# A change to a kernel

A Trainium2 kernel in raw Bass. Each change is traced through the code before it is run; then its result is given, and at the end why.

## The inputs

From the reference program:

~~~python
D_MODEL = 1024
BATCH = 1
SEQ = 512
DEPTH = 1
DEC_BATCH = 8
DEC_SEQ = 1
PAST_LEN = 4096
PAGE_SIZE = 128
D_MIX = D_MODEL
D_REC = D_MIX // 2
D_CONV = D_MIX - D_REC
REC_HEADS = 8
REC_HEAD_DIM = D_REC // REC_HEADS
REC_CONV_W = 4
RG_C = 8.0
CONF_CONV_W = 31
N_MEM = 256
XA_HEADS = 4
XA_HEAD_DIM = D_MODEL // XA_HEADS
N_EXPERTS = 64
TOP_K = 8
N_GROUPS = 8
TOPK_GROUPS = 4
D_EXPERT = D_MODEL // 4
D_SHARED = D_EXPERT
ROUTED_SCALE = 2.5
EXPERT_BLOCK = 128
LN_EPS = 1e-5
ALPHA = (2 * DEPTH) ** 0.25
BETA = (8 * DEPTH) ** -0.25
kernel_name = 'hymba_griffin_conformer_moe_decoder_step'
~~~

The reference program's inputs, by name, type and shape:

~~~text
x_prompt: float32 [1, 512, 1024]
x_sample: float32 [8, 1, 1024]
mem_prompt: float32 [1, 256, 1024]
state_rglru_h: float32 [1, 8, 512]
state_rglru_conv: float32 [1, 8, 3, 512]
state_dwconv: float32 [1, 8, 30, 512]
cache_mem_k: float32 [1, 8, 256, 4, 256]
cache_mem_v: float32 [1, 8, 256, 4, 256]
w_in: float32 [1, 1024, 2048]
b_in: float32 [1, 2048]
w_conv_a: float32 [1, 4, 512]
b_conv_a: float32 [1, 512]
w_rg_a: float32 [1, 8, 64, 64]
b_rg_a: float32 [1, 512]
w_rg_x: float32 [1, 8, 64, 64]
b_rg_x: float32 [1, 512]
rg_lambda: float32 [1, 512]
w_conv_b: float32 [1, 31, 512]
b_conv_b: float32 [1, 512]
ln_c_g: float32 [1, 512]
ln_c_b: float32 [1, 512]
w_out: float32 [1, 1024, 1024]
ln1_g: float32 [1, 1024]
ln1_b: float32 [1, 1024]
w_q: float32 [1, 1024, 1024]
w_k: float32 [1, 1024, 1024]
w_v: float32 [1, 1024, 1024]
w_o: float32 [1, 1024, 1024]
ln2_g: float32 [1, 1024]
ln2_b: float32 [1, 1024]
w_router: float32 [1, 1024, 64]
router_bias: float32 [1, 64]
w1_e: float32 [1, 64, 1024, 256]
w3_e: float32 [1, 64, 1024, 256]
w2_e: float32 [1, 64, 256, 1024]
w1_s: float32 [1, 1024, 256]
w3_s: float32 [1, 1024, 256]
w2_s: float32 [1, 256, 1024]
ln3_g: float32 [1, 1024]
ln3_b: float32 [1, 1024]
~~~

## The kernel

This version passes the check below. Parts that the changes do not touch are left out, as marked.

~~~python
from contextlib import ExitStack
import math
import concourse.bass as bass
from concourse import mybir
ALU = mybir.AluOpType
ACT = mybir.ActivationFunctionType
AX = mybir.AxisListType
F32 = mybir.dt.float32
I32 = mybir.dt.int32
U32 = mybir.dt.uint32
BF16 = mybir.dt.bfloat16
P = 128
D = 1024
KC = D // P
SEQ, NS = 512, 8
T = SEQ + NS
HALF = T // 2
RC = 4
TT = 5
N_MEM, XH, XD = 256, 4, 256
E, FE, TOPK = 64, 256, 8
WA, WB = 4, 31
ALPHA = 2.0 ** 0.25
EPS = 1e-5
RG_C = 8.0
ROUTED_SCALE = 2.5
CAP = 112
NROW = T * TOPK
FAR = 8192.0
ROUNDS = (T + CAP - 1) // CAP
NB = 8
PAR_SPEC = [("b_in", 16), ("w_conv_a", 16), ("b_conv_a", 4), ("b_rg_a", 4), ("b_rg_x", 4), ("rg_lambda", 4),
            ("b_conv_b", 4), ("ln_c_g", 4), ("ln_c_b", 4), ("ln1_g", 8), ("ln1_b", 8), ("ln2_g", 8), ("ln2_b", 8)]
PAR_AT = {}
_row = 0
for _n, _k in PAR_SPEC:
    PAR_AT[_n] = _row
    _row += _k
NPAR = _row
GROUPS = [(f"x{c}", "AV"[c % 2]) for c in range(KC)] + [("par", "V")]
GROUPS += [(f"zv{c}", "A") for c in range(RC)] + [("st", "V"), ("cb", "V")] + [(f"zs{c}", "A") for c in range(RC)]
GROUPS += [(f"zu{c}", "A") for c in range(RC)] + [(f"zg{c}", "A") for c in range(RC)]
GROUPS += [("mt0", "A"), ("mt1", "A"), ("v0", "A"), ("tails", "A")]
GROUPS += [(f"ra{c}", "A") for c in range(RC)] + [(f"ri{c}", "A") for c in range(RC)]
GROUPS += [("k0", "A"), ("cmean", "V"), ("k1", "A"), ("cvar", "A"), ("kt0", "A"), ("kt1", "A"), ("hlast", "V")]
# ... lines 46 to 54 stand in the diff
           ("rt1", "A"), ("x20", "A"), ("rtT", "A")]
GROUPS += [(f"x2{t}", "A") for t in range(1, TT)]
GROUPS += [("h3b0", "V"), ("h1a1", "A"), ("h3a1", "V"), ("h1b1", "A"), ("h3b1", "V"), ("rank", "V"), ("count", "V")]
GROUPS += [(f"so{t}", "V") for t in range(TT)]
GID = {name: g for g, (name, _) in enumerate(GROUPS)}
LAST_ORDER = [4, 0, 1, 2, 3]
PARTS = [(0, 5), (5, 8)]
POOL_ROWS = (0, 1)
PE_ROWS = [(2, 3, 4), (6, 7)]
DVE_ROWS = [(0,), (5,)]
SMALL_ROWS = [(0, 2, 3, 4), (5, 6, 7)]
PAIR = {f"so{t}": t % 3 for t in range(TT)}
POOL_CHUNKS = (3,)
A0, A1, A2, A3, A4 = 0, 4160, 8320, 12480, 16640
A_SIZE = A4 + 2080
def at_least(e, n):
    return not isinstance(e, int) or e >= n
def exists(e):
    return not isinstance(e, int) or e < E
def width(t):
    return P if t < TT - 1 else NS
def decoder_step(nc: bass.Bass, ins, outs):
    I = ins
    (o_yp, o_ys, o_hp, o_cap, o_cbp, o_mk, o_mv, o_hs, o_cas, o_cbs) = outs
    with ExitStack() as ctx:
        def sb(name, shape, dt=F32):
            return ctx.enter_context(nc.sbuf_tensor(name, shape, dt))
        def sem(name):
            return ctx.enter_context(nc.semaphore(name))
        x2_rows = nc.dram_tensor("x2_rows", [T, D], F32)
        q_rows = nc.dram_tensor("q_rows", [NS, D], F32)
        y_rows = nc.dram_tensor("y_rows", [NROW, D], F32)
        arena = sb("arena", [P, 3 * 8192])
        act_mem = sb("act_mem", [P, A_SIZE])
        kv_mem = sb("kv_mem", [P, 4096])
        mk_mem = sb("mk_mem", [P, 2048])
# ... lines 91 to 97 stand in the diff
        rstd = sb("rstd", [P, T])
        tail = sb("tail", [38, 2, 512])
        h0t = sb("h0t", [P, RC, NS])
        c8 = sb("c8", [P, 8, RC])
        eps_t = sb("eps_t", [P, 1])
        small = sb("small", [P, 44])
        psum = ctx.enter_context(nc.psum_tensor("psum", [P, 4, D], F32))
        def rows(at, k):
            return act_mem[:, at:at + k * T].rearrange("p (k t) -> p k t", k=k)
        def halves(ap):
            return ap.rearrange("p (h t) -> p h t", h=2)
        def col(name, c):
            return par[:, PAR_AT[name] + c:PAR_AT[name] + c + 1]
        xT = rows(A0, KC)
        gT, uT = rows(A1, RC), rows(A1 + RC * T, RC)
        gluT, rT = rows(A2, RC), rows(A2 + RC * T, RC)
        cT, ucT = rows(A3, RC), rows(A3 + RC * T, RC)
        thT = rows(A4, RC)
        x_tok = act_mem[:, A3:A3 + TT * D].rearrange("p (t n) -> p t n", t=TT)
        raw_par = act_mem[0:P, A1:A1 + P]
        raw_wcb = act_mem[0:P, A1 + P:A1 + 2 * P]
        cbT = act_mem[:, A4 + 960:A4 + 1920].rearrange("p (c n) -> p c n", c=RC)
        caT = act_mem[:, A4 + 1920:A4 + 1920 + 96].rearrange("p (c n) -> p c n", c=RC)
        cprod = act_mem[:, A4:A4 + 240].rearrange("p (b j) -> p b j", b=NS)
        tap_mem = kv_mem[:, 2048:4096].rearrange("p (b n) -> p b n", b=4)
        csum = act_mem[:, A4 + 240:A4 + 248]
        sq = rows(A1, KC)
        sq_c = rows(A2, RC)
        st_cb = mk_mem[0:120, 0:1024].rearrange("p (r n) -> p r n", r=2)
        st_ca = mk_mem[0:24, 1024:1536]
        st_h = mk_mem[0:NS, 1536:2048]
        mem_tok = mk_mem[:, :].rearrange("p (m n) -> p m n", m=2)
        memT = kv_mem[:, 0:2048].rearrange("p (k m) -> p k m", k=KC)
        keyT = memT
        memT_late = act_mem[:, A2 + RC * T:A2 + RC * T + KC * P].rearrange("p (k m) -> p k m", k=KC)
        v_tok = kv_mem[:, 2048:4096].rearrange("p (m n) -> p m n", m=2)
        k_tok = mem_tok
        qT = rows(A2, KC)
        prT = rows(A1, KC)
        oT = rows(A3, KC)
        probs = act_mem[:, A4:A4 + 2048].rearrange("p (b h m) -> p b h m", b=2, h=XH)
        q_s = mk_mem[0:NS, 0:1024]
        junk = mk_mem[:, 1024:1280]
        ss = mk_mem[:, 1280:1344].rearrange("p (m n) -> p m n", m=2)
        sp = mk_mem[0:32, 1344:1600]
        spread_p = act_mem[:, A4 + 1024:A4 + 1536].rearrange("p (m h q) -> p m h q", m=2, h=XH)
        o_s = q_s
        xsum = act_mem[:, A4:A4 + T].rearrange("p (k t) -> p k t", k=1)
        base = act_mem[:, A1:A1 + TT * D].rearrange("p (t n) -> p t n", t=TT)
        ys = act_mem[:, 9280:9280 + 2048].rearrange("p (b n) -> p b n", b=2)
        silu = act_mem[:, 11328:11328 + 4 * CAP].rearrange("p (b n) -> p b n", b=2)
        sh1 = rows(A3, 2)
        shT = rows(A3 + 2 * T, 2)
        onehot = act_mem[:, 14560:14560 + TT * CAP].bitcast(BF16).rearrange("p (b t s) -> p b t s", b=2, t=TT)
        hidT = act_mem[:, 15840:15840 + 4 * CAP].rearrange("p (b n) -> p b n", b=2)
        xg = [act_mem[:, 0:D], act_mem[:, D:2 * D], mk_mem[:, 0:D], mk_mem[:, D:2 * D]]
        xgT = act_mem[:, 2048:2048 + 2 * KC * CAP].rearrange("p (b k s) -> p b k s", b=2, k=KC)
        place = act_mem[:, A4:A4 + TT * E].rearrange("p (t e) -> p t e", t=TT)
        table = act_mem[:, A4 + 320:A4 + 320 + 3 * TT * E].bitcast(BF16).rearrange("p (t e c) -> p t e c", t=TT, e=E)
        picked = act_mem[:, A4 + 1280:A4 + 1280 + 2 * NB].rearrange("p (n c) -> p n c", c=2)
        idx_y = sb("idx_y", [P, NB], U32)
        idx_x = sb("idx_x", [P, NB], U32)
        over = sb("over", [P, 1], I32)
        ln3g, ln3b = kv_mem[:, 0:1024], kv_mem[:, 1024:2048]
        R = [kv_mem[:, 2048 + 320 * n:2368 + 320 * n].rearrange("p (t e) -> p t e", t=TT) for n in range(6)]
        score_t = kv_mem[0:E, 0:T]
        rbias = mk_mem[:, 0:64]
        rmax = mk_mem[:, 64:64 + 320].rearrange("p (t g j) -> p t g j", t=TT, g=8)
        gscore = mk_mem[:, 384:424].rearrange("p (t g) -> p t g", t=TT)
        grank = mk_mem[:, 424:464].rearrange("p (t g) -> p t g", t=TT)
        top8 = mk_mem[:, 464:504].rearrange("p (t g) -> p t g", t=TT)
        gsum = mk_mem[:, 504:509]
        row8 = mk_mem[:, 509:514]
        rmask = mk_mem[:, 514:519]
        tile8 = mk_mem[:, 1290:1295]
        wsum = mk_mem[:, 520:584]
        tri8 = mk_mem[:, 584:648].rearrange("p (g j) -> p g j", g=8)
# ... lines 175 to 181 stand in the diff
        rounds_t = small[:, 38:38 + ROUNDS - 1]
        st6 = sb("st6", [P, 2, 6])
        y_in = [arena[:, 8192 * n:8192 * n + 8192].rearrange("p (j n) -> p j n", j=TOPK) for n in range(3)]
        def wb_tap(c, j):
            return wcb[:, j * RC + c:j * RC + c + 1]
        def wslot(n):
            return arena[:, 8192 * n:8192 * n + 8192].rearrange("p (k n) -> p k n", k=KC)
        def cache(n, b):
            return arena[:, 8192 * n + 2048 * b:8192 * n + 2048 * b + 2048].rearrange("p (m n) -> p m n", m=2)
        def ew(n):
            at = 6144 * n
            return (arena[:, at:at + 4096].rearrange("p (w k n) -> p w k n", w=2, k=KC),
                    arena[:, at + 4096:at + 6144].rearrange("p (k n) -> p k n", k=2))
        q_all = arena[:, 0:NS * D].rearrange("p (b n) -> p b n", b=NS)
        w1s = arena[:, 16384:18432].rearrange("p (k n) -> p k n", k=KC)
        w3s = arena[:, 18432:20480].rearrange("p (k n) -> p k n", k=KC)
        w2s = arena[:, 20480:22528].rearrange("p (k n) -> p k n", k=2)
        s_full = sem("s_full")
        s_emA = sem("s_emA")
        s_emV = sem("s_emV")
        s_par = sem("s_par")
        s_par2 = sem("s_par2")
        s_wcbl = sem("s_wcbl")
        s_state = sem("s_state")
        s_x = sem("s_x")
        s_gw = sem("s_gw")
        s_mem = sem("s_mem")
        s_load = [sem(f"s_load{n}") for n in range(12)]
        s_win = [sem(f"s_win{n}") for n in range(4)]
        s_wo = [sem(f"s_wo{n}") for n in range(4)]
        s_out = sem("s_out")
        s_tailout = sem("s_tailout")
        s_stateout = sem("s_stateout")
        s_kout = sem("s_kout")
        s_const = sem("s_const")
        s_gwz = sem("s_gwz")
        s_late = sem("s_late")
# ... lines 219 to 251 left out
        s_lnw = sem("s_lnw")
        s_sel = sem("s_sel")
# ... lines 254 to 284 left out
        def emptied(eng, g):
            who = GROUPS[g][1]
            n = sum(1 for _, w in GROUPS[:g + 1] if w == who)
            eng.wait_ge(s_emA if who == "A" else s_emV, n)
        def wait_out(eng, name):
            emptied(eng, GID[name])
        def wait_full(eng, name):
            eng.wait_ge(s_full, GID[name] + 1)
        def bank(name):
            return psum[:, PAIR.get(name, GID[name] % 4), :]
# ... lines 295 to 303 left out
        def _(sp):
# ... lines 305 to 333 left out
            sp.dma_start(o_cbs[0, :, 29, :], tail[30:38, 1, :]).then_inc(s_tailout, 16)
            wait_full(sp, "k1")
            big(5, 0, I["w_q"][0])
            for m in range(2):
                wait_out(sp, f"k{m}")
                sp.dma_start(o_mk[0, 0, m * P:(m + 1) * P].rearrange("m h d -> m (h d)"), k_tok[:, m, :]).then_inc(s_kout, 16)
            wait_out(sp, "hlast")
            sp.dma_start(o_hp[0], tail[0:1, 0, :]).then_inc(s_out, 16)
            sp.dma_start(o_hs[0], tail[1:9, 0, :]).then_inc(s_out, 16)
            wait_full(sp, "wo7")
            big_cache(6, 1, I["cache_mem_k"], 0)
            wait_full(sp, "v1b")
            big_cache(7, 2, I["cache_mem_k"], 4)
            wait_out(sp, "v1b")
            sp.dma_start(o_mv[0, 0, P:2 * P].rearrange("m h d -> m (h d)"), v_tok[:, 1, :]).then_inc(s_out, 16)
            wait_full(sp, "q7")
            wait_out(sp, "qs")
            sp.dma_start(q_rows[:, :], q_s).then_inc(s_qrow, 16)
            sp.wait_ge(s_qrow, 16)
            for b in range(NS):
                sp.dma_start(q_all[:, b, :], q_rows[b:b + 1, :].broadcast_to([P, D])).then_inc(s_qall[b // 2], 16)
            sp.wait_ge(s_ss, 4)
            w_o = I["w_o"][0].rearrange("(k p) n -> p k n", p=P)
            for n in range(4):
                sp.dma_start(wslot(1)[:, :, 256 * n:256 * n + 256], w_o[:, :, 256 * n:256 * n + 256]).then_inc(s_wo[n], 16)
            sp.wait_ge(s_ss, NS)
            big_cache(9, 2, I["cache_mem_v"], 0)
            big_cache(10, 0, I["cache_mem_v"], 4)
            wait_full(sp, "osa")
            sp.dma_start(w1s, I["w1_s"][0].rearrange("(k p) n -> p k n", p=P)).then_inc(s_load[11], 16)
            sp.dma_start(w3s, I["w3_s"][0].rearrange("(k p) n -> p k n", p=P)).then_inc(s_load[11], 16)
            sp.dma_start(w2s, I["w2_s"][0].rearrange("(k p) n -> p k n", p=P)).then_inc(s_load[11], 16)
            def expert(n, e, s):
                wu, wd = ew(n)
                sp.dma_start(wu[:, 0], I["w1_e"][0, e].rearrange("(p k) n -> p k n", k=KC)).then_inc(s, 16)
                sp.dma_start(wu[:, 1], I["w3_e"][0, e].rearrange("(p k) n -> p k n", k=KC)).then_inc(s, 16)
                sp.dma_start(wd, I["w2_e"][0, e].rearrange("(k p) n -> p k n", p=P)).then_inc(s, 16)
            wait_full(sp, "osb")
            expert(0, 0, s_w[0])
            wait_full(sp, "xb7")
            expert(1, 1, s_w[1])
            wait_out(sp, "rank")
            sp.dma_start(ln3g, I["ln3_g"][0].rearrange("(a n) -> a n", a=1).broadcast_to([P, D])).then_inc(s_lnw, 16)
            sp.dma_start(ln3b, I["ln3_b"][0].rearrange("(a n) -> a n", a=1).broadcast_to([P, D])).then_inc(s_lnw, 16)
            wait_full(sp, "so4")
            expert(2, 2, s_w[2])
            expert(3, 3, s_w[3])
            with sp.Fori(0, E // 4 - 1) as i:
                for n in range(4):
                    sp.wait_ge(m_y, 4 * i + (n + 1))
                    expert(n, 4 * i + (n + 4), s_w[n])
            sp.wait_ge(s_over, 1)
            sp.wait_ge(m_y, E)
            n_max = sp.value_load(over[0:1, 0:1], min_val=0, max_val=T)
            with sp.If(n_max > CAP):
                with sp.Fori(1, E * (ROUNDS - 1) + 1) as i:
                    sp.wait_ge(f_sem["it"], i)
                    expert(0, (i - 1) % E, f_sem["w"])
            for p in range(2):
                sp.wait_ge(m_s[p], 16 * (E // 2))
            sp.wait_ge(s_done, 1)
            for n, t in enumerate(LAST_ORDER):
                w = width(t)
                if n >= 3:
                    sp.wait_ge(s_rowv, n - 2)
                for q, (j0, j1) in enumerate(PARTS):
                    sp.dma_start(y_in[n % 3][0:w, j0:j1, :],
                                 y_rows[t * D:t * D + w * TOPK, :].rearrange("(p j) n -> p j n", j=TOPK)[:, j0:j1, :]).then_inc(
                        s_yin[q][n % 3], 16)
            sp.wait_ge(s_out, 16 * (2 + 2))
            sp.wait_ge(s_final, 16 * TT)
            sp.wait_ge(s_tailout, 16 * 4)
            sp.wait_ge(s_stateout, 16 * 2)
            sp.wait_ge(s_kout, 16 * 2)
        @block.gpsimd
        def _(gp):
            load_parameters(gp, PAR_SPEC[8:], s_par2)
            gp.memset(ident[:, :], 0.0).then_inc(s_const, 1)
            gp.dma_start(st_h, I["state_rglru_h"][0]).then_inc(s_state, 16)
            gp.dma_start(st_ca, I["state_rglru_conv"][0].rearrange("b j n -> (b j) n")).then_inc(s_state, 16)
            for r in range(2):
                gp.dma_start(st_cb[:, r, :], I["state_dwconv"][0, 4 * r:4 * r + 4].rearrange("b j n -> (b j) n")).then_inc(s_state, 16)
            gp.wait_ge(s_const, 1)
# ... lines 417 to 420 left out
            gp.memset(ones[:, :], 1.0).then_inc(s_const, 1)
            gp.memset(eps_t[:, :], EPS).then_inc(s_const, 1)
            gp.memset(gate_w[:, :, :, :], 0.0).then_inc(s_gwz, 1)
            gp.wait_ge(s_gwz, 1)
            for m, name in enumerate(("w_rg_a", "w_rg_x")):
                for q in range(2):
                    gp.dma_start(gate_w[64 * q:64 * q + 64, m, :, 64 * q:64 * q + 64],
# ... lines 428 to 441 left out
            gp.memset(tri, 1.0).then_inc(s_late, 1)
            gp.iota(slots, pattern=[[1, CAP]], base=0, channel_multiplier=0, allow_small_or_imprecise_dtypes=True).then_inc(s_late, 1)
            gp.wait_ge(s_late, 2)
            gp.affine_select(out=tri, in_=tri, compare_op=ALU.is_gt, fill=0.0, base=0, pattern=[[1, P]],
# ... lines 446 to 449 left out
            gp.memset(rmask, 1.0).then_inc(s_late, 1)
# ... lines 451 to 456 left out
            gp.affine_select(out=rmask[:, 4:5], in_=rmask[:, 4:5], compare_op=ALU.is_gt, fill=0.0, base=NS,
# ... lines 458 to 460 left out
            gp.dma_start(rbias, I["router_bias"][0].rearrange("(a n) -> a n", a=1).broadcast_to([P, E])).then_inc(s_rt, 16)
            wait_full(gp, "h3b1")
# ... lines 463 to 537 left out
        def _(pe):
# ... lines 539 to 543 left out
            def mm(out, lhsT, rhs, first, last):
                return pe.matmul(out, lhsT, rhs, start=first, stop=last)
            def wide(name, w, act, ks, before=None):
                ps = open_group(name)
                for n, k in enumerate(ks):
                    if before is not None:
                        before(k)
                    for h in range(2):
                        last = mm(ps[:, 512 * h:512 * h + HALF], w(k), act(k)[:, HALF * h:HALF * h + HALF],
# ... lines 553 to 607 left out
            def memory(names, w, s, first=0):
                pe.wait_ge(s, 16)
                for m, name in enumerate(names, first):
                    ps = open_group(name)
                    for k in range(KC):
                        for n in range(2):
                            last = mm(ps[:, 512 * n:512 * n + 512], memT[:, k, m * P:(m + 1) * P],
# ... lines 615 to 628 left out
            for m, name in enumerate(("ra", "ri")):
                for c in range(RC):
                    wide(f"{name}{c}", lambda k: gate_w[:, m, c, :], lambda k: ucT[:, c, :], range(1))
# ... lines 632 to 666 left out
            def value_half(name, n):
                ps = open_group(name)
                pe.wait_ge(s_memc, 1)
                for k in range(KC):
                    last = mm(ps[:, 0:512], memT_late[:, k, :], wslot(2)[:, k, 512 * n:512 * n + 512], k == 0, k == KC - 1)
# ... lines 672 to 686 left out
            def scores(t):
                ps = open_group(f"sc{t}")
                for h in range(XH):
                    for d in range(2):
                        last = mm(ps[:, XD * h:XD * h + XD], qT[:, 2 * h + d, t * P:(t + 1) * P], keyT[:, 2 * h + d, :],
# ... lines 692 to 701 left out
            def prompt_out(j):
# ... lines 703 to 705 left out
                for m in range(2):
                    last = mm(ps[:, 0:SEQ], v_tok[:, m, j * P:(j + 1) * P], prT[:, 2 * (j // 2) + m, 0:SEQ], m == 0, m == 1)
                last.then_inc(s_full, 1)
            def turn_sample_scores():
                ps = open_group("ssT")
                pe.wait_ge(s_ss, NS)
                for m in range(2):
                    last = turn(ps[0:32, m * P:(m + 1) * P], ss[:, m, :])
                last.then_inc(s_full, 1)
            def turn_sample_probs():
                ps = open_group("spT")
                pe.wait_ge(s_prob, 5)
                for m in range(2):
                    last = turn(ps[:, 32 * m:32 * m + 32], sp[:, m * P:(m + 1) * P], 32)
                last.then_inc(s_full, 1)
            def half_wide(name, w, act, ks, h, before=None):
                ps = open_group(name)
                for n, k in enumerate(ks):
                    if before is not None:
                        before(k)
                    last = mm(ps[:, 0:HALF], w(k), act(k)[:, HALF * h:HALF * h + HALF], n == 0, n == len(ks) - 1)
                last.then_inc(s_full, 1)
            def project(name, h):
                j = int(name[2])
                if h == 0 and j % 2 == 0:
                    pe.wait_ge(s_wo[j // 2], 16)
                if (h, j) == (0, 0):
                    wait_out(pe, "o7")
                half_wide(name, lambda k: wslot(1)[:, k, j * P:(j + 1) * P], lambda k: oT[:, k, :], range(KC), h)
            for name in ATTENTION:
                if name == "ssT":
                    turn_sample_scores()
                elif name == "spT":
                    turn_sample_probs()
                elif name[0] == "o":
                    prompt_out(int(name[1]))
                elif name[0] == "x":
# ... lines 743 to 749 stand in the diff
            def sample_out(half, name, slot):
                pe.wait_ge(s_load[9 + half], 16 * 4)
                ps = open_group(name)
                for h in range(XH):
                    for b in range(4 * half, 4 * half + 4):
                        for m in range(2):
                            last = mm(ps[0:NS, XD * h:XD * h + XD], spread_p[:, m, h, NS * b:NS * b + NS],
                                      cache(slot, b % 4)[:, m, XD * h:XD * h + XD], (b % 4, m) == (0, 0), (b % 4, m) == (3, 1))
                last.then_inc(s_full, 1)
            def half_mean(name, h, turn_no):
                pe.wait_ge(s_xsum, turn_no)
                half_wide(name, lambda k: mean_d[:, :], lambda k: xsum[:, 0, :], range(1), h)
            def half_var(name, h):
                half_wide(name, lambda k: mean_d[:, :], lambda k: sq[:, k, :], range(KC), h,
                          before=lambda k: pe.wait_ge(s_sq, norm_at[0] + k + 1))
                norm_at[0] += KC
            sample_out(0, "osa", 2)
            half_mean("mean2a", 0, 2)
            sample_out(1, "osb", 0)
            half_var("var2a", 0)
            wait_out(pe, "osb")
            ps = open_group("osT")
            for j in range(KC):
                last = turn(ps[:, NS * j:NS * j + NS], o_s[:, j * P:(j + 1) * P], NS)
            last.then_inc(s_full, 1)
            wait_out(pe, "osT")
            for c in range(KC):
                project(f"xb{c}", 1)
            def shared_up(name, h):
                w, j = (w1s, w3s)["13".index(name[1])], "ab".index(name[2])
                half_wide(name, lambda k: w[:, k, j * P:(j + 1) * P], lambda k: xT[:, k, :], range(KC), h)
            pe.wait_ge(s_load[11], 16 * 3)
            pe.wait_ge(s_ln, RC + 2 * KC)
            shared_up("h1a0", 0)
            half_mean("mean2b", 1, 3)
            shared_up("h3a0", 0)
            half_var("var2b", 1)
            shared_up("h1b0", 0)
            pe.wait_ge(s_wr, 16)
            def router(name, h, before=None):
                ps = open_group(name)
                for k in range(KC):
                    if before is not None:
                        before(k)
                    last = mm(ps[0:E, 0:HALF], wr[:, k, :], xT[:, k, HALF * h:HALF * h + HALF], k == 0, k == KC - 1)
                last.then_inc(s_full, 1)
            def turn_x(t):
                w = width(t)
                ps = open_group(f"x2{t}")
                for k in range(KC):
                    last = turn(ps[0:w, k * P:(k + 1) * P], xT[:, k, t * P:t * P + w])
                last.then_inc(s_full, 1)
            router("rt0", 0)
            router("rt1", 1, before=lambda k: pe.wait_ge(s_ln, RC + 2 * KC + k + 1))
            turn_x(0)
            wait_out(pe, "rt1")
            ps = open_group("rtT")
            for t in range(TT):
                w = width(t)
                last = turn(ps[0:w, E * t:E * t + E], score_t[:, t * P:t * P + w], E)
            last.then_inc(s_full, 1)
            for t in range(1, TT):
                turn_x(t)
            shared_up("h3b0", 0)
            for name in ("h1a1", "h3a1", "h1b1", "h3b1"):
                shared_up(name, 1)
# ... lines 816 to 829 stand in the diff
            def shared_out(t):
                w = width(t)
                if t >= 3:
                    wait_out(pe, f"so{t - 3}")
                ps = bank(f"so{t}")
                for k in range(2):
                    for n in range(2):
                        last = mm(ps[0:w, 512 * n:512 * n + 512], shT[:, k, t * P:t * P + w], w2s[:, k, 512 * n:512 * n + 512],
                                  k == 0, k == 1)
                last.then_inc(s_full, 1)
            pe.wait_ge(s_table, 1)
            def find(n, e):
                for t in range(TT):
                    last = mm(psum[0:CAP, 3, 512 * (n % 2):512 * (n % 2) + 6], onehot[:, n % 2, t, :], table[:, t, e, :],
                              t == 0, t == TT - 1)
                return last
            def turn_rows(n):
                for k in range(KC):
                    at = 512 * (k // 4) + CAP * (k % 4)
                    last = turn(psum[:, 1, at:at + CAP], xg[n % 4][0:CAP, k:D:KC], CAP)
                return last
            def up(b, part):
                wu, _ = ew(part)
                for j in range(4):
                    at = 512 * b + CAP * j
                    for k in range(KC):
                        last = mm(psum[:, 2, at:at + CAP], wu[:, j // 2, k, P * (j % 2):P * (j % 2) + P], xgT[:, b, k, :],
                                  k == 0, k == KC - 1)
                return last
            def down(b, part):
                _, wd = ew(part)
                for n in range(2):
                    for k in range(2):
                        last = mm(psum[0:CAP, 0, 512 * n:512 * n + 512], hidT[:, b, CAP * k:CAP * k + CAP],
                                  wd[:, k, 512 * n:512 * n + 512], k == 0, k == 1)
                return last
            def a_step(e, n):
                pe.wait_ge(m_oh, e + 1)
                if at_least(e, 2):
                    pe.wait_ge(m_idx, e - 1)
                find(n, e).then_inc(m_ip, 1)
            def b_step(e, n, gath):
                pe.wait_ge(m_g[n % 4], gath)
                if at_least(e, 1):
                    pe.wait_ge(m_xc, e)
                turn_rows(n).then_inc(m_xt, 1)
            def c_step(e, n, wait_w):
                pe.wait_ge(m_xc, e + 1)
                pe.wait_ge(s_w[n % 4], wait_w)
                if at_least(e, 2):
                    pe.wait_ge(m_hd, e - 1)
                up(n % 2, n % 4).then_inc(m_h, 1)
            def y_step(e, n):
                pe.wait_ge(m_hd, e + 1)
                if at_least(e, 1):
                    pe.wait_ge(m_ya, e)
                    pe.wait_ge(m_yv, e)
                down(n % 2, n % 4).then_inc(m_y, 1)
            a_step(0, 0)
            a_step(1, 1)
            shared_out(0)
            shared_out(1)
            a_step(2, 2)
            shared_out(2)
            a_step(3, 3)
            shared_out(3)
            shared_out(4)
            wait_out(pe, "so4")
            b_step(0, 0, 16)
            c_step(0, 0, 48)
            b_step(1, 1, 16)
            def step(e, k, i):
                c_step(e, k % NB, 48 * (2 * i + (k // 4 + 1)))
                if exists(e + 1):
                    b_step(e + 1, (k + 1) % NB, 16 * (2 * i + ((k + 1) // 4 + 1)))
                y_step(e - 1, (k - 1) % NB)
                if exists(e + 3):
                    a_step(e + 3, (k + 3) % NB)
            LAST = E // NB - 1
            for k in range(1, NB + 1):
                step(k, k, 0)
            with pe.Fori(1, LAST) as i:
                for k in range(1, NB + 1):
                    step(NB * i + k, k, i)
            for k in range(1, NB):
                step(NB * LAST + k, k, LAST)
            y_step(E - 1, NB - 1)
            pe.wait_ge(s_over, 1)
            n_max = pe.value_load(over[0:1, 0:1], min_val=0, max_val=T)
            with pe.If(n_max > CAP):
                pe.wait_ge(m_ya, E)
                pe.wait_ge(m_yv, E)
                with pe.Fori(0, E * (ROUNDS - 1)) as i:
                    pe.wait_ge(f_sem["oh"], i + 1)
                    find(0, i % E).then_inc(f_sem["ip"], 1)
                    pe.wait_ge(f_sem["g"], 16 * i + 16)
                    turn_rows(0).then_inc(f_sem["xt"], 1)
                    pe.wait_ge(f_sem["xc"], i + 1)
                    pe.wait_ge(f_sem["w"], 48 * i + 48)
                    up(0, 0).then_inc(f_sem["h"], 1)
                    pe.wait_ge(f_sem["hd"], i + 1)
# ... lines 931 to 933 left out
            for n, t in enumerate(LAST_ORDER):
# ... lines 935 to 939 left out
                for q in range(2):
                    pe.wait_ge(s_yin[q][n % 3], 16 * (n // 3 + 1))
                    for j in PE_ROWS[q]:
                        for h in range(2):
                            last = mm(psum[0:w, n % 4, 512 * h:512 * h + 512], ident[0:w, 0:w],
# ... lines 945 to 947 left out
        def _(act):
# ... lines 949 to 1063 left out
            for name in ATTENTION:
                if name == "ssT":
                    act.wait_ge(s_smax, 5)
                    act.activation(sp, bank("ssT")[0:32, 0:N_MEM], ACT.Exp, bias=small[0:32, 25:26], scale=XD ** -0.5,
                                   accum_out=small[0:32, 26:27]).then_inc(s_emA, 1)
                elif name == "spT":
                    wait_full(act, "spT")
                    act.wait_ge(s_zero, 1)
                    for m in range(2):
                        last = act.activation(spread_p[:, m, :, 0:64:NS + 1],
                                              bank("spT")[:, 32 * m:32 * m + 32].rearrange("p (b h) -> p h b", h=XH), ACT.Copy)
# ... lines 1075 to 1077 left out
                elif name[0] == "o":
                    take_out(int(name[1]))
                elif name[0:2] == "sc":
                    softmax_exp(int(name[2]))
                elif name[0:2] == "pt":
# ... lines 1083 to 1125 left out
            act.activation(R[0][:, 0:4, :], bank("rtT")[:, 0:4 * E].rearrange("p (t e) -> p t e", t=4), ACT.Copy).then_inc(s_ssum, 1)
            act.activation(R[0][0:NS, 4, :], bank("rtT")[0:NS, 4 * E:5 * E], ACT.Copy).then_inc(s_emA, 1)
# ... lines 1128 to 1189 left out
        def _(dve):
            count = [0]
            def chain(ins):
                count[0] += 1
                ins.then_inc(s_v, 1)
                return count[0]
            def link(ins):
                dve.wait_ge(s_v, chain(ins))
# ... lines 1198 to 1233 left out
            def conv_prompt(x, out, taps, wtap, bias, chunks):
# ... lines 1235 to 1243 left out
                dve.wait_ge(s_v, count[0])
            def wa_tap(c, j):
                return col("w_conv_a", j * RC + c)
            def wb_row(c):
                return wcb[:, c:(WB - 1) * RC:RC].unsqueeze(1).broadcast_to([P, NS, WB - 1])
            def wa_row(c):
                a = PAR_AT["w_conv_a"]
                return par[:, a + c:a + (WA - 1) * RC:RC].unsqueeze(1).broadcast_to([P, NS, WA - 1])
# ... lines 1252 to 1340 left out
            def softmax_scale(t):
                so = 16 + 4 * (t % 2)
                wait_out(dve, f"sc{t}")
                dve.wait_ge(s_ssum, (XH - 1) * (t + 1))
                if t > 0:
                    dve.wait_ge(s_v, count[0])
                    dve.wait_ge(s_prob, t)
                link(dve.reciprocal(small[:, 27:31], small[:, so:so + 4]))
# ... lines 1349 to 1376 left out
            for b in range(NS):
                sample_scores(b)
            def half(ap, h):
                return ap[:, HALF * h:HALF * h + HALF]
            def half_residual(name, h):
                k = int(name[2])
                wait_full(dve, name)
                x = half(xT[:, k, :], h)
                dve.scalar_tensor_tensor(x, x, ALPHA, bank(name)[:, 0:HALF], ALU.mult, ALU.add).then_inc(s_emV, 1)
                wait_out(dve, name)
                if k > 0:
                    total = half(xsum[:, 0, :], h)
                    ins = dve.tensor_tensor(total, half(xT[:, 0, :], h) if k == 1 else total, x, ALU.add)
                    if k < KC - 1:
                        link(ins)
                    else:
                        ins.then_inc(s_xsum, 1)
            def half_center(name, h):
                wait_full(dve, name)
                for k in range(KC):
                    x = half(xT[:, k, :], h)
                    ins = dve.tensor_tensor(x, x, bank(name)[:, 0:HALF], ALU.subtract)
                    if k < KC - 1:
                        ins.then_inc(s_sub, 1)
                    else:
                        ins.then_inc(s_emV, 1)
                        wait_out(dve, name)
                        dve.sem_inc(s_sub, 1)
            def half_scale(name, h):
                wait_out(dve, name)
                link(dve.reciprocal(half(rstd[:, :], h), half(rstd[:, :], h)))
                for k in range(KC):
                    x = half(xT[:, k, :], h)
                    dve.tensor_tensor(x, x, half(rstd[:, :], h), ALU.mult).then_inc(s_nrm, 1)
            def gated(name, h):
                j = "ab".index(name[2])
                wait_full(dve, name)
# ... lines 1414 to 1426 stand in the diff
            wait_out(dve, "osa")
            dve.tensor_tensor(o_s, o_s, bank("osb")[0:NS, :], ALU.add).then_inc(s_emV, 1)
            half_scale("var2a", 0)
            for c in range(KC):
                half_residual(f"xb{c}", 1)
            half_center("mean2b", 1)
            gated("h3a0", 0)
            half_scale("var2b", 1)
            dve.memset(R[0], 0.0).then_inc(s_rz, 1)
            dve.memset(place, -1.0).then_inc(s_late2, 1)
            dve.wait_ge(s_late2, 1)
            dve.wait_ge(s_rt, 16)
            dve.wait_ge(s_late, 9)
            wait_out(dve, "rtT")
            dve.wait_ge(s_ssum, (XH - 1) * 4 + 1)
            score, biased, sel, tmp, left = R[0], R[1], R[2], R[3], R[4]
            link(dve.tensor_tensor(biased, score, rbias.unsqueeze(1).broadcast_to([P, TT, E]), ALU.add))
            for t in range(TT):
                for g in range(8):
                    n = chain(dve.max(rmax[:, t, g, :], biased[:, t, 8 * g:8 * g + 8]))
            dve.wait_ge(s_v, n)
            link(dve.tensor_tensor(gscore, rmax[:, :, :, 0], rmax[:, :, :, 1], ALU.add))
            mine = gscore.unsqueeze(3).broadcast_to([P, TT, 8, 8])
            other = gscore.unsqueeze(2).broadcast_to([P, TT, 8, 8])
            link(dve.tensor_tensor(pair, other, mine, ALU.is_equal))
            link(dve.tensor_tensor(pair, pair, tri8.unsqueeze(1).broadcast_to([P, TT, 8, 8]), ALU.mult))
            link(dve.tensor_tensor(pair2, other, mine, ALU.is_gt))
            link(dve.tensor_tensor(pair, pair, pair2, ALU.add))
            link(dve.tensor_reduce(grank, pair, AX.X, ALU.add))
            link(dve.tensor_scalar(grank, grank, 4.0, None, ALU.is_lt))
            gated("h3b0", 0)
            gm = grank.unsqueeze(3).broadcast_to([P, TT, 8, 8])
            b4 = biased.rearrange("p t (g j) -> p t g j", g=8)
            t4 = tmp.rearrange("p t (g j) -> p t g j", g=8)
            link(dve.tensor_tensor(t4, b4, gm, ALU.mult))
            link(dve.tensor_scalar(grank, grank, 1.0, 1e30, ALU.subtract, ALU.mult))
            link(dve.tensor_tensor(t4, t4, gm, ALU.add))
            for t in range(TT):
                n = chain(dve.max(top8[:, t, :], tmp[:, t, :]))
            dve.wait_ge(s_v, n)
            for t in range(TT):
# ... lines 1468 to 1475 stand in the diff
            link(dve.reciprocal(gsum, gsum))
            link(dve.tensor_scalar(gsum, gsum, ROUTED_SCALE, None, ALU.mult))
            link(dve.tensor_tensor(tmp, tmp, gsum.unsqueeze(2).broadcast_to([P, TT, E]), ALU.mult))
            link(dve.tensor_copy(table[:, :, :, 3], tmp))
            link(dve.tensor_tensor(tmp, tmp, table[:, :, :, 3], ALU.subtract))
            link(dve.tensor_copy(table[:, :, :, 4], tmp))
            link(dve.tensor_tensor(table[:, :, :, 5], tmp, table[:, :, :, 4], ALU.subtract))
            link(dve.tensor_copy(table[:, :, :, 0], row8.unsqueeze(2).broadcast_to([P, TT, E])))
            link(dve.tensor_copy(table[:, :, :, 1], tile8.unsqueeze(2).broadcast_to([P, TT, E])))
            link(dve.memset(wsum, 1.0))
            for t in range(TT):
                n = chain(dve.tensor_tensor_scan(left[:, t, :], wsum, sel[:, t, :], 0.0, ALU.mult, ALU.add))
            dve.wait_ge(s_v, n)
            link(dve.tensor_scalar(table[:, :, :, 2], left, 1.0, None, ALU.subtract))
            gated("h3a1", 1)
            gated("h3b1", 1)
            wait_full(dve, "rank")
            link(dve.scalar_tensor_tensor(place[:, :, 0:E], bank("rank")[:, 0:TT * E].rearrange("p (t e) -> p t e", t=TT),
                                          1.0, sel, ALU.add, ALU.mult))
            dve.tensor_scalar(place[:, :, 0:E], place[:, :, 0:E], 1.0, None, ALU.subtract).then_inc(s_emV, 1)
            wait_full(dve, "count")
            dve.tensor_reduce(cmax, bank("count")[:, 0:E], AX.X, ALU.max).then_inc(s_emV, 1)
            wait_out(dve, "count")
            dve.tensor_copy(over[:, :], cmax).then_inc(s_over, 1)
            wait_out(dve, "rank")
            dve.sem_inc(s_table, 1)
            def shared_sum(t):
                w = width(t)
                wait_full(dve, f"so{t}")
                wait_out(dve, f"x2{t}")
                dve.wait_ge(s_x2out, 16 * TT)
                dve.scalar_tensor_tensor(base[0:w, t, :], base[0:w, t, :], ALPHA, bank(f"so{t}")[0:w, :],
                                         ALU.mult, ALU.add).then_inc(s_emV, 1)
            def oh(n, e, numbers):
                return dve.tensor_tensor(onehot[:, n % 2, :, :], place[:, :, bass.ds(e, 1)].broadcast_to([P, TT, CAP]),
                                         numbers.unsqueeze(1).broadcast_to([P, TT, CAP]), ALU.is_equal)
            def indices(n, s, base_count):
# ... lines 1513 to 1646 left out
~~~

## The check

Each version is built for the chip and then run in the instruction-level simulator with its race detector on. The run must end, and the outputs must be finite and agree with the reference within bounds. A version can fail by a data race, a semaphore race, a deadlock, NaN or inf, wrong values, a read of memory that it has not written, or a refusal by the build. The simulator fills memory that was never written with NaN and refuses most reads of bytes that still belong to an earlier tile.

## Change 1, to the kernel above

~~~diff
--- before.py
+++ after.py
@@ -46,9 +46,9 @@
 GROUPS += [(f"wo{c}", "V") for c in range(KC)] + [("mean1", "V"), ("v1a", "A"), ("var1", "A"), ("v1b", "A")]
 GROUPS += [(f"q{c}", "A") for c in range(KC)] + [("qs", "A")]
 ATTENTION = ["sc0", "sc1", "sc2", "pt0", "sc3", "pt1", "pt2", "pt3", "o0", "o1", "o2", "o3", "o4", "o5", "o6", "o7",
-             "xa0", "ssT", "xa1", "xa2", "spT"]
+             "xa0", "xa1", "ssT", "xa2", "xa3", "spT"]
 GROUPS += [(name, "V" if name[0] == "x" else "A") for name in ATTENTION]
-GROUPS += [(f"xa{c}", "V") for c in range(3, KC)]
+GROUPS += [(f"xa{c}", "V") for c in range(4, KC)]
 GROUPS += [("osa", "A"), ("mean2a", "V"), ("osb", "V"), ("var2a", "A"), ("osT", "A")]
 GROUPS += [(f"xb{c}", "V") for c in range(KC)]
 GROUPS += [("h1a0", "A"), ("mean2b", "V"), ("h3a0", "V"), ("var2b", "A"), ("h1b0", "A"), ("rt0", "A"),
@@ -91,7 +91,7 @@
         ident = sb("ident", [P, P])
         mean_d = sb("mean_d", [P, P])
         mean_c = sb("mean_c", [P, P])
-        ones = sb("ones", [P, P])
+        ones = sb("ones", [P, P], BF16)
         par = sb("par", [P, NPAR])
         wcb = sb("wcb", [P, WB * RC])
         gate_w = sb("gate_w", [P, 2, RC, P])
@@ -175,7 +175,8 @@
         pair = mk_mem[:, 648:968].rearrange("p (t g j) -> p t g j", t=TT, g=8)
         pair2 = mk_mem[:, 968:1288].rearrange("p (t g j) -> p t g j", t=TT, g=8)
         cmax = mk_mem[:, 1288:1289]
-        tri = gate_w[:, 0, 0, :]
+        tri = gate_w[:, 0, 0, 0:64].bitcast(BF16)
+        sel_b = kv_mem[:, 520:680].bitcast(BF16).rearrange("p (t e) -> p t e", t=TT)
         slots = gate_w[:, 0, 1, 0:CAP]
         slots_r = gate_w[:, 0, 2, 0:CAP]
         wr = gate_w[:, 1, :, :].rearrange("p c n -> p (c n)").rearrange("p (k e) -> p k e", k=KC)
@@ -743,7 +744,7 @@
                     project(name, 0)
                 else:
                     {"sc": scores, "pt": turn_probs}[name[0:2]](int(name[2]))
-            for c in range(3, KC):
+            for c in range(4, KC):
                 project(f"xa{c}", 0)
             wait_out(pe, "spT")
             pe.wait_ge(s_spr, 1)
@@ -816,14 +817,13 @@
             pe.wait_ge(s_late, 9)
             pe.wait_ge(s_sel, 1)
             ps = open_group("rank")
-            sel = R[2]
             for t in range(TT):
                 for u in range(t + 1):
-                    last = mm(ps[:, E * t:E * t + E], tri if u == t else ones[:, :], sel[:, u, :], u == 0, u == t)
+                    last = mm(ps[:, E * t:E * t + E], tri if u == t else ones[:, :], sel_b[:, u, :], u == 0, u == t)
             last.then_inc(s_full, 1)
             ps = open_group("count")
             for t in range(TT):
-                last = mm(ps[:, 0:E], ones[:, :], sel[:, t, :], t == 0, t == TT - 1)
+                last = mm(ps[:, 0:E], ones[:, :], sel_b[:, t, :], t == 0, t == TT - 1)
             last.then_inc(s_full, 1)
             wait_out(pe, "h1b1")
             wait_out(pe, "count")
@@ -1414,13 +1414,14 @@
                 wait_out(dve, "h1" + name[2:])
                 dve.tensor_tensor(half(shT[:, j, :], h), half(sh1[:, j, :], h), bank(name)[:, 0:HALF], ALU.mult).then_inc(s_emV, 1)
             half_residual("xa0", 0)
+            half_residual("xa1", 0)
             wait_full(dve, "ssT")
             link(dve.tensor_reduce(small[0:32, 24:25], bank("ssT")[0:32, 0:N_MEM], AX.X, ALU.max))
             dve.tensor_scalar(small[0:32, 25:26], small[0:32, 24:25], -XD ** -0.5, None, ALU.mult).then_inc(s_smax, 1)
             wait_out(dve, "ssT")
             link(dve.reciprocal(small[0:32, 31:32], small[0:32, 26:27]))
             dve.tensor_scalar(sp, sp, small[0:32, 31:32], None, ALU.mult).then_inc(s_prob, 1)
-            for c in range(1, KC):
+            for c in range(2, KC):
                 half_residual(f"xa{c}", 0)
             half_center("mean2a", 0)
             wait_full(dve, "osb")
@@ -1468,8 +1469,8 @@
                 n = chain(dve.match_replace(left[:, t, :], top8[:, t, :], tmp[:, t, :], -2e30))
             dve.wait_ge(s_v, n)
             link(dve.tensor_scalar(sel, left, -2e30, None, ALU.is_equal))
-            dve.tensor_tensor(sel, sel, rmask.unsqueeze(2).broadcast_to([P, TT, E]), ALU.mult).then_inc(s_sel, 1)
-            dve.wait_ge(s_sel, 1)
+            link(dve.tensor_tensor(sel, sel, rmask.unsqueeze(2).broadcast_to([P, TT, E]), ALU.mult))
+            dve.tensor_copy(sel_b, sel).then_inc(s_sel, 1)
             link(dve.tensor_tensor(tmp, score, sel, ALU.mult))
             link(dve.tensor_reduce(gsum, tmp, AX.X, ALU.add))
             link(dve.tensor_scalar(gsum, gsum, 1e-30, None, ALU.max))
~~~

### Trace

1. The diff, hunk by hunk.
- ATTENTION and GROUPS: `xa1` moves before `ssT`, and `xa3` joins before `spT`; the tail list starts at `xa4`. GID, the banks (GID % 4) and the s_emV/s_emA thresholds are touched.
- `ones` becomes BF16.
- `tri` becomes 64 fp32 columns of gate_w seen as 128 bf16. `sel_b` is new: kv_mem columns 520:680 seen as bf16.
- PE: the loop of tail projections starts at 4.
- PE: `rank` and `count` read `sel_b` instead of `R[2]`.
- DVE: the residual for `xa1` goes before `ssT`, and the later loop starts at 2.
- DVE: the mask product is linked, then a copy to `sel_b` increments s_sel.

2. Group order. Could the new order break the counts or hang? With `xa0` as group g, the order becomes xa0 g, xa1 g+1, ssT g+2, xa2 g+3, xa3 g+4, spT g+5, xa4 g+6. The old list had xa0, ssT, xa1, xa2, spT, xa3: also six entries before xa4, so every later GID and bank is unchanged. V groups in order are xa0, xa1, xa2, xa3, and DVE empties xa0, xa1, then 2 to 7. A groups in order are ssT, spT, as ACT walks the same list. The thresholds match.

3. Bank reuse. `open_group` itself is left out; banks repeat every four groups. xa3 reuses xa0's bank, and spT reuses xa1's; DVE empties both before it reaches `wait_full(dve, "ssT")`. xa4 reuses ssT's bank, emptied by ACT's exp, which waits for s_smax 5. DVE produces that after ssT is full, and ssT's turn waits only on s_ss besides its bank. xa5 reuses xa2's, emptied after the s_prob increment. `turn_sample_probs` waits for s_prob 5, which DVE posts after ACT's exp, needing no later PE work. No cycle.

4. Weight waits in `project`: j = 0 waits s_wo[0], j = 2 waits s_wo[1], and j = 1 and 3 inherit them on PE's own stream. The new positions keep 0, 1, 2, 3, so all four columns blocks are loaded.

5. Does the earlier `xa1` residual write `xsum` onto live bytes? `xsum` is act_mem A4 to A4+520, over `probs` buffer 0 (A4 to A4+1024), which pt2 turned last. DVE waits for xa1 full, and the Trainium skill on TensorE says matmuls start and complete in program order, so pt0 to pt3 have finished reading. `spread_p` starts at A4+1024, clear of it. The k == 1 sum reads xT row 0, whose residual was awaited by `wait_out(dve, "xa0")`. Closed.

6. Operand types. `ones`, `tri` and `sel_b` are all bf16, so each rank and count matmul has two bf16 operands and an fp32 PSUM output. Values are 0 or 1, exact in bf16, and sums accumulate in fp32. The shapes: `tri` 64 fp32 = 128 bf16, matching pattern [[1, P]]; `sel_b` 160 fp32 = 320 bf16 = 5 * 64. Whether another matmul in the omitted lines uses `ones` is not printed.

7. Selection writer. `link(dve.tensor_tensor(sel, sel, rmask...))` waits for the mask product, then `dve.tensor_copy(sel_b, sel).then_inc(s_sel, 1)`. All 320 columns on 128 partitions are written. PE has `pe.wait_ge(s_sel, 1)` before rank. The removed DVE wait on s_sel guarded `sel`, now guarded by the link; the next op reads `sel`, not `sel_b`. Closed.

8. Who else owns kv_mem 520:680? `score_t` is columns 0:520 (T = 520), so it ends exactly where `sel_b` begins. `keyT`/`memT` covers 0:2048, but its last readers are scores, which precede the router on PE, and DVE's writes follow `wait_out(dve, "rtT")`. `R` begins at 2048. The remaining owner is `ln3g, ln3b = kv_mem[:, 0:1024], kv_mem[:, 1024:2048]`: `ln3g` contains all of 520:680.

9. When does the ln3g load run? On sp:
`wait_out(sp, "rank")`
`sp.dma_start(ln3g, ...).then_inc(s_lnw, 16)`.
The wait is s_emV at the number of V groups through rank. In GROUPS the tail reads `("rank", "V"), ("count", "V")`, so the threshold stops one short of count. Who posts it? DVE: `wait_full(dve, "rank")`, then the place product, then `dve.tensor_scalar(place..., 1.0, None, ALU.subtract).then_inc(s_emV, 1)`. That chain depends on rank's s_full increment only.

10. Who reads `sel_b` after rank? PE, in `count`: five matmuls `mm(ps[:, 0:E], ones[:, :], sel_b[:, t, :], t == 0, t == TT - 1)`, issued after rank's `last.then_inc(s_full, 1)`. Their completion is posted by the next s_full increment. DVE waits for it at `wait_full(dve, "count")`, which comes after the rank emptying.

11. Is there any other edge from count's reads to the DMA? The earlier sp waits (`wait_full(sp, "osb")`, `wait_full(sp, "xb7")`) are lower s_full values. `wait_full(sp, "so4")` stands after both ln3 loads. PE's in-order execution orders rank before count, but gives no order between count and a DMA released by rank. Before the change count read `R[2]`, columns 2688:3008, which ln3g never touches, so `wait_out(sp, "rank")` was then sufficient for `score_t`. With `sel_b` inside ln3g, a DMA write and a PE read of the same bytes are unordered.

12. Would timing hide it? Count is five 64-column matmuls and will usually finish before DVE empties rank and the DMA's bytes land, so the values may well be right. The race detector asks for an ordering edge, and the printed lines hold none. Rank's own reads are ordered through s_full.

13. Weighing: the group reorder, the bf16 shapes and the s_sel hand-over all hold. The unordered pair, the ln3g load against count's reads of `sel_b`, stands on every schedule as a missing edge. The forecast is a data race on kv_mem 520:680.

Verdict before the run: it fails with a data race (chance of passing: 7 in 100).

### Result

The version failed with a data race.

~~~text
RaceCondition: Single-core race (core 0)
WRITE(kv_mem) without proper synchronization with prior op READ(kv_mem) which is PE instruction #1179, but this WRITE is only synchronized with PE instructions through #1178. The current op is SDMA packets on HWDGE queue of SP (qSPDynamicHW) engines 0,1,2,3,4,5,6,7,8,9,10,11,12,13,14,15 (#75 on engine 0).
Prior Instruction I-2131 :  PE Matmult wait:S[s_emV]>=40 out=[dt.float32@psum_set+1024:[[4096, 128], [1, 64]]] in=[dt.bfloat16@kv_mem_set+1040:[[8192, 128], [1, 64]], dt.bfloat16@ones_set:[[128, 128], [1, 128]]] start_tensor_calc=True stop_tensor_calc=False tile_size=(128, 128) tile_position=(0, 0) 
Current Instruction I-149 :  SP DMACopy wait:S[s_emV]>=42 out=[dt.float32@kv_mem_set:[[4096, 128], [1, 1024]]] in=[dt.float32@in_ln3_g_dram_set:[[0, 128], [1, 1024]]] queue=qSPDynamicHW mode=Copy oob_is_err=True cce_op=AluOpType.bypass single_packet=False ant_dge_precooked=True  update:S[s_lnw]+=16
~~~

## Trying a fix

Steps 9 to 11 found it: the `ln3g` load waits `s_emV>=42`, `rank`'s emptying, while `count`'s first matmul, PE #1179, reads `sel_b` at bf16 offset 1040, column 520. The load must wait for `count`'s emptying, 43; that keeps `sel_b` in place.

~~~diff
--- before.py
+++ after.py
@@ -374,5 +374,5 @@
             wait_full(sp, "xb7")
             expert(1, 1, s_w[1])
-            wait_out(sp, "rank")
+            wait_out(sp, "count")
             sp.dma_start(ln3g, I["ln3_g"][0].rearrange("(a n) -> a n", a=1).broadcast_to([P, D])).then_inc(s_lnw, 16)
             sp.dma_start(ln3b, I["ln3_b"][0].rearrange("(a n) -> a n", a=1).broadcast_to([P, D])).then_inc(s_lnw, 16)
~~~

DVE empties `count` only after `wait_full(dve, "count")`, which follows all five matmuls, so the load is ordered after every read of `sel_b`. No printed wait between `rank` and `count` needs the ln3 loads, so no cycle appears, and no count or space changes. The remaining risk is a second fault in left-out lines, such as another matmul on `ones` or the bf16 build of `tri`; the simulator has already passed `rank`. Chance of passing: 89 in 100.

The patched version passed the check.

The pass confirms that loading after `count`'s emptying orders the write behind all reads of `sel_b`; the patched version was not run on a chip. The patch cures the fault with one wait and keeps the whole change. It gives up only the overlap of the ln3 loads with `count` and its emptying; `ln3b`, columns 1024:2048, holds no `sel_b` and waits along. The emptying is more than the rule asks: a wait for `count`'s own `s_full` increment would already follow every printed read of `sel_b`.

## Why change 1 failed

A load that refills bytes that an engine's compute instructions read has to wait for the last of those reads. The Trainium skill's architecture overview calls engines independent, ordered only by semaphores. Before the change `count` read `R[2]`, outside `ln3g`, so rank's emptying was enough.

Nothing in the failing version holds the DMA back until `count` has read, so a chip could overwrite the selection first.

The trace in hindsight. The forecast was right, by the real cause. Steps 9 to 11 decided it, and they hold.

The result bears out step 12 on the detector: the message objects to the missing synchronization, not to a wrong value. Whether the values would have come out right is not shown. Step 3 rested on the left-out `open_group`, and step 6 left other uses of `ones` open; the patched version keeps the bf16 operands and the new group order, so neither fails the check there.

To carry over. When an operand moves into a region that a later DMA refills, list every access to the new bytes and check that the DMA's wait covers them all, not only the first consumer.
